# A change to a kernel

A Trainium2 kernel in Tile for eight cores. Each change is traced through the code before it is run; then its result is given, and at the end why.

## The inputs

From the reference program:

~~~python
D_MODEL = 2048
BATCH = 1
SEQ = 256
DEPTH = 1
CHUNK = 128
A_GROUPS = 8
A_WIDTH = 1024
A_GROUP_DIM = A_WIDTH // A_GROUPS
B_HEADS = 8
B_HEAD_DIM = 128
B_WIDTH = B_HEADS * B_HEAD_DIM
Q_BLOCK = 128
N_EXPERTS = 32
TOP_K = 4
D_EXPERT = 512
SWIGLU_LIMIT = 7.0
SWIGLU_ALPHA = 1.702
DEEPNORM_ALPHA = (2.0 * DEPTH) ** 0.25
DEEPNORM_BETA = (8.0 * DEPTH) ** -0.25
LN_EPS = 1e-5
NEG_INF = -1e30
IN_SPLITS = (A_WIDTH, 2 * A_WIDTH, 2 * A_WIDTH + B_WIDTH, 2 * A_WIDTH + 2 * B_WIDTH,
             2 * A_WIDTH + 3 * B_WIDTH, 2 * A_WIDTH + 3 * B_WIDTH + B_HEADS,
             2 * A_WIDTH + 3 * B_WIDTH + B_HEADS + D_MODEL)
IN_COLS = 2 * A_WIDTH + 3 * B_WIDTH + B_HEADS + 2 * D_MODEL
kernel_name = "hybrid_sgu_fox_moe_deepnorm_adaln"
_drawn_inputs = setup_float32
def setup_float32(seed: int = 0) -> dict:
    key = jax.random.key(0)
    ks = jax.random.split(key, 24)
    L, D, E, F = DEPTH, D_MODEL, N_EXPERTS, D_EXPERT
    def nrm(k, shape, scale):
        return jax.random.normal(k, shape, jnp.float32) * scale
    tril = jnp.tril(jnp.ones((CHUNK, CHUNK), jnp.float32))
    return {
        "x": nrm(ks[0], (BATCH, SEQ, D), 1.0),
        "c": nrm(ks[1], (BATCH, D), 1.0),
        "w_ada": nrm(ks[2], (L, D, 6 * D), 0.1 * D ** -0.5),
        "b_ada": nrm(ks[3], (L, 6 * D), 0.02),
        "w_in": nrm(ks[4], (L, D, IN_COLS), D ** -0.5),
        "b_f": 2.0 + nrm(ks[5], (L, B_HEADS), 0.5),
        "sgu_ln_g": 1.0 + nrm(ks[6], (L, A_GROUPS, A_GROUP_DIM), 0.02),
        "spatial_w": tril * nrm(ks[7], (L, A_GROUPS, CHUNK, CHUNK), CHUNK ** -0.5),
        "spatial_b": 1.0 + nrm(ks[8], (L, A_GROUPS, CHUNK), 0.02),
        "w_proj_a": nrm(ks[9], (L, A_WIDTH, D), A_WIDTH ** -0.5),
        "w_proj_b": nrm(ks[10], (L, B_WIDTH, D), B_WIDTH ** -0.5),
        "w_o": nrm(ks[11], (L, D, D), DEEPNORM_BETA * D ** -0.5),
        "ln1_g": 1.0 + nrm(ks[12], (L, D), 0.02),
        "ln1_b": nrm(ks[13], (L, D), 0.02),
        "router_w": nrm(ks[14], (L, D, E), D ** -0.5),
        "router_b": nrm(ks[15], (L, E), 0.01),
        "w_gate": nrm(ks[16], (L, E, D, F), D ** -0.5),
        "b_gate": nrm(ks[17], (L, E, F), 0.02),
        "w_up": nrm(ks[18], (L, E, D, F), D ** -0.5),
        "b_up": nrm(ks[19], (L, E, F), 0.02),
        "w_down": nrm(ks[20], (L, E, F, D), DEEPNORM_BETA * F ** -0.5),
        "b_down": nrm(ks[21], (L, E, D), 0.02),
        "ln2_g": 1.0 + nrm(ks[22], (L, D), 0.02),
        "ln2_b": nrm(ks[23], (L, D), 0.02),
    }
def setup_float32(seed=0):
    import zlib
    import numpy as np
    out = dict(_drawn_inputs(seed))
    spreads = {}
    factors = {'sgu_ln_g': 5.105,
     'spatial_b': 7.315,
     'router_b': 2.717,
     'b_gate': 8.0,
     'b_up': 8.0,
     'b_down': 6.401,
     'ln2_g': 2.831,
     'ln2_b': 2.879}
    for name, (base, spread) in spreads.items():
        noise = np.random.default_rng([zlib.crc32(name.encode()), seed]).standard_normal(out[name].shape)
        drawn = base * np.exp(spread * noise) if base else spread * noise
        out[name] = __import__('jax').numpy.asarray(drawn.astype(out[name].dtype))
    for name, factor in factors.items():
        out[name] = (out[name] * factor).astype(out[name].dtype)
    return out
def setup_inputs():
    return {k: jnp.asarray(v).astype(jnp.bfloat16) for k, v in setup_float32(0).items()}
~~~

## The kernel

This version passes the check below. Parts that the changes do not touch are left out, as marked.

~~~python
import contextlib
from concourse import mybir
import concourse.bass as bass
AX = ("core_a", "core_b", "hbm")
BF = mybir.dt.bfloat16
F32 = mybir.dt.float32
ALU = mybir.AluOpType
ACT = mybir.ActivationFunctionType
XAX = mybir.AxisListType.X
GROUPS = [list(range(8))]
ALPHA = 2.0 ** 0.25
EPS = 1e-5
C = 128
def input_shard_spec():
    return {
        "b_f": (None, AX),
        "sgu_ln_g": (None, AX, None),
        "spatial_w": (None, AX, None, None),
        "spatial_b": (None, AX, None),
        "w_proj_a": (None, None, AX),
        "w_proj_b": (None, None, AX),
        "w_o": (None, None, AX),
        "router_w": (None, AX, None),
        "w_gate": (None, AX, None, None),
        "b_gate": (None, AX, None),
        "w_up": (None, AX, None, None),
        "b_up": (None, AX, None),
        "w_down": (None, AX, None, None),
    }
def kernel(tc, ins, outs):
    nc = tc.nc
    V, A, G, T = nc.vector, nc.scalar, nc.gpsimd, nc.tensor
# ... lines 33 to 37 left out
    def load(dst, src, depth=None):
        depth = depth or depth_now[0]
        i = nc.sync.dma_start(out=dst, in_=src)
        if len(hist) >= depth:
            tc.add_manual_dep(
                i.ins, hist[-depth].ins.name,
                mybir.DependencyInfo(mybir.DependencyClass.Sync, mybir.DependencyReason.DATA),
                reason="keep the DMA queue shallow")
        hist.append(i)
        return i
    def small(dst, src):
        nc.sync.dma_start(out=dst, in_=src)
    with contextlib.ExitStack() as es:
        wp = es.enter_context(tc.sbuf_pool(name="wts", bufs=14))
        mp = es.enter_context(tc.sbuf_pool(name="mid", bufs=5))
        sp0 = es.enter_context(tc.sbuf_pool(name="one", bufs=1))
        pp = es.enter_context(tc.psum_pool(name="ps", bufs=8))
        es.enter_context(tc.manual_schedule(engines={mybir.EngineType.PE}))
        shared = {"t2": 4, "t1": 8, "o": 2, "keep": 1, "lnv": 1}
        tags = {}
        for n_ in ("th2", "g2n", "t1", "yT", "sq", "gg", "uu", "tg", "y2", "S", "SC"):
            tags[n_] = "t2"
        for n_ in ("vg", "uT", "yab", "ymix", "nlb", "pe0", "pe1", "mo", "yb", "yo", "fo", "P", "PT", "act", "o3", "snd"):
            tags[n_] = "t1"
        for n_ in ("condb", "gate", "o"):
            tags[n_] = "o"
        tags["axo"] = tags["x1a"] = "keep"
        tags["lnv"] = "lnv"
        class sp:
            @staticmethod
            def tile(shape, dt, name):
                tag = tags.get(name)
                if tag:
                    return sp0.tile(shape, dt, name=name, tag=tag, bufs=shared[tag])
                return sp0.tile(shape, dt, name=name)
        def bank(dt=F32):
            return pp.tile([128, 512 if dt == F32 else 1024], dt, name="bank", tag="bank")
        def wtile(shape, name):
            return wp.tile(shape, BF, name=name, tag="w")
        def mtile(shape, name):
            return mp.tile(shape, BF, name=name, tag="m")
        def ada_src(j):
            return ins["w_ada"][0, :, bass.ds(pid_sp * 256 + j * 2048, 256)].rearrange("(k p) f -> p k f", p=128)
        def win_src(col, n):
            return ins["w_in"][0, :, bass.ds(col, n)].rearrange("(k p) f -> p k f", p=128)
        def parts(dst, src, n=16, p=4):
            for i in range(p):
                load(dst[:, i * n // p:(i + 1) * n // p], src[:, i * n // p:(i + 1) * n // p])
        vecc = sp.tile([16, 128], BF, name="vecc")
        small(vecc[:], ins["c"][0, :].rearrange("(k p) -> k p", p=128))
        x = mtile([128, 2, 2048], "x")
        for tt in range(2):
            for h in range(2):
                load(x[:, tt, h * 1024:(h + 1) * 1024], ins["x"][0, tt * 128:(tt + 1) * 128, h * 1024:(h + 1) * 1024])
        bada = sp.tile([6, 256], BF, name="bada")
        small(bada[:], ins["b_ada"][0, :].rearrange("(j r) -> j r", j=6)[:, bass.ds(pid_sp * 256, 256)])
        ada = [None] * 6
        def load_ada(j):
            ada[j] = wtile([128, 16, 256], "ada%d" % j)
            parts(ada[j], ada_src(j))
        load_ada(0)
        load_ada(1)
        wg = []
        def load_g(ab):
            wg.append(wtile([128, 16, 256], "wg%d" % ab))
            parts(wg[ab], win_src(pid_sp * 256 + (5128, 7176)[ab], 256))
        load_g(0)
        wvf = wtile([128, 16, 129], "wvf")
        load(wvf[:, :, 128:129], win_src(pid_sp + 5120, 1))
        parts(wvf[:, :, 0:128], win_src(pid_sp * 128 + 4096, 128), p=2)
        bft = sp.tile([128, 1], BF, name="bft")
        small(bft[:], ins["b_f"][0, :].partition_broadcast(128))
        wkq = wtile([128, 2, 16, 128], "wkq")
        parts(wkq[:, 0], win_src(pid_sp * 128 + 3072, 128), p=2)
        parts(wkq[:, 1], win_src(pid_sp * 128 + 2048, 128), p=2)
        wau = wtile([128, 2, 16, 128], "wau")
        parts(wau[:, 0], win_src(pid_sp * 128 + 1024, 128), p=2)
        sw = sp.tile([128, 128], BF, name="sw")
        small(sw[:], ins["spatial_w"][0, 0])
        sb = sp.tile([128, 128], BF, name="sb")
        small(sb[:], ins["spatial_b"][0, 0].partition_broadcast(128))
        parts(wau[:, 1], win_src(pid_sp * 128, 128), p=2)
        vecs = sp.tile([65, 128], BF, name="vecs")
        small(vecs[0:16, :], ins["ln1_g"][0, :].rearrange("(k p) -> k p", p=128))
        small(vecs[16:32, :], ins["ln1_b"][0, :].rearrange("(k p) -> k p", p=128))
        small(vecs[32:48, :], ins["b_gate"][0].rearrange("e (f p) -> (e f) p", p=128))
        small(vecs[48:64, :], ins["b_up"][0].rearrange("e (f p) -> (e f) p", p=128))
        small(vecs[64:65, :], ins["sgu_ln_g"][0])
        load_g(1)
        wpr = wtile([128, 2, 8, 256], "wpr")
        parts(wpr[:, 1], ins["w_proj_b"][0].rearrange("(k p) f -> p k f", p=128), 8, 2)
        parts(wpr[:, 0], ins["w_proj_a"][0].rearrange("(k p) f -> p k f", p=128), 8, 2)
        rw = sp.tile([128, 2, 32], BF, name="rw")
        small(rw[:], ins["router_w"][0].rearrange("(m p) e -> p m e", p=128))
        rb = sp.tile([128, 32], BF, name="rb")
        small(rb[:], ins["router_b"][0].partition_broadcast(128))
        wo = wtile([128, 16, 256], "wo")
        parts(wo, ins["w_o"][0].rearrange("(k p) f -> p k f", p=128))
        for j in (2, 4, 3, 5):
            load_ada(j)
        bd = sp.tile([128, 512], BF, name="bd")
        for n in range(4):
            small(bd[32 * n:32 * n + 32, :], ins["b_down"][0, :, n * 512:(n + 1) * 512])
        def load_lnv(which):
            t = sp.tile([128, 2, 512], BF, name="lnv")
            for i, nm in enumerate((which + "_g", which + "_b")):
                small(t[:, i, :], ins[nm][0, :].rearrange("(c f) -> c f", c=4).unsqueeze(1).to_broadcast([4, 32, 512]))
            return t
        xT = mtile([128, 16, 256], "xT")
# ... lines 147 to 149 left out
        modf = sp.tile([128, 8, 2, 2], F32, name="modf")
        ABf = sp.tile([128, 8, 4], F32, name="ABf")
        abf = sp.tile([128, 8, 64], F32, name="abf")
        g2c = sp.tile([128, 8, 2], F32, name="g2c")
        lpf = sp.tile([128, 8, 70], F32, name="lpf")
        ident2 = sp.tile([128, 2, 256], BF, name="ident2")
        V.memset(ident2[:], 0.0)
        for tt in range(2):
            G.affine_select(out=ident2[:, tt, :], in_=ident2[:, tt, :], pattern=[[-1, 256]],
                            compare_op=ALU.not_equal, fill=1.0, base=tt * 128, channel_multiplier=1)
        ident = ident2[:, 0, 0:128]
        onesf = sp.tile([128, 128], F32, name="onesf")
        V.memset(onesf[:], 1.0)
        onesb = sp.tile([128, 128], BF, name="onesb")
# ... lines 164 to 168 left out
        U = sp.tile([128, 128], F32, name="U")
        G.affine_select(out=U[:], in_=onesf[:], pattern=[[1, 128]], compare_op=ALU.is_ge, fill=0.0,
                        base=0, channel_multiplier=-1)
        Ub = sp.tile([128, 128], BF, name="Ub")
        G.affine_select(out=Ub[:], in_=onesb[:], pattern=[[1, 128]], compare_op=ALU.is_ge, fill=0.0,
                        base=0, channel_multiplier=-1)
        Us = sp.tile([128, 128], BF, name="Us")
        G.affine_select(out=Us[:], in_=onesb[:], pattern=[[1, 128]], compare_op=ALU.is_gt, fill=0.0,
                        base=0, channel_multiplier=-1)
        Mneg = sp.tile([128, 128], BF, name="Mneg")
# ... lines 179 to 181 left out
        iof = sp.tile([128, C], F32, name="iof")
        G.iota(iof[:], pattern=[[1, C]], base=1, channel_multiplier=0, allow_small_or_imprecise_dtypes=True)
        epsr = sp.tile([1, 3], F32, name="epsr")
        V.memset(epsr[:], 0.0)
        V.memset(epsr[:, 1:2], EPS)
        nhalf = sp.tile([128, 2], F32, name="nhalf")
        V.memset(nhalf[:], -0.5)
        def rsqrt(dst, v, n):
            V.tensor_scalar(dst, v, EPS, None, ALU.add)
            G.tensor_tensor(dst, dst, nhalf[:, 0:n], ALU.pow)
        pv = bank(BF)
        T.transpose(pv[:, 0:16], vecc[:], ident[0:16, 0:16])
        cT_ = sp.tile([128, 16], F32, name="cT_")
        V.tensor_copy(cT_[:], pv[:, 0:16])
        th = sp.tile([128, 16], F32, name="th")
        A.activation(th[:], cT_[:], ACT.Tanh, scale=0.5)
        c2 = sp.tile([128, 16], F32, name="c2")
        V.tensor_scalar(c2[:], cT_[:], 0.5, None, ALU.mult)
        cond = sp.tile([128, 16], BF, name="cond")
# ... lines 201 to 212 left out
        bTt = sp.tile([128, 12], F32, name="bTt")
        V.tensor_copy(bTt[:], pvb[:, 0:12])
        bT = bTt[:].rearrange("p (m j) -> p j m", m=2)
        def mod_cols(pm, c, j):
            for m in range(2):
                for k in range(16):
                    T.matmul(pm[:, 2 * c + m:2 * c + m + 1], lhsT=ada[j][:, k, m * 128:(m + 1) * 128],
                             rhs=cond[:, k:k + 1], start=(k == 0), stop=(k == 15))
# ... lines 221 to 223 left out
        mod = sp.tile([128, 2, 2], F32, name="mod")
# ... lines 225 to 230 left out
        def warm(ap, n):
            pw_ = bank()
            for i in range(n):
                T.matmul(pw_[:, 0:256], lhsT=ident, rhs=ap, start=(i == 0), stop=(i == n - 1))
# ... lines 235 to 242 left out
        axo = sp.tile([128, 2, 256], F32, name="axo")
        vg = sp.tile([128, 2, 128], F32, name="vg")
        vb = sp.tile([128, 2, 128], BF, name="vb")
        fx = sp.tile([128, 2], F32, name="fx")
        def ztok(w, n):
            pz = bank()
            for tt in range(2):
                for k in range(16):
                    T.matmul(pz[:, tt * n:(tt + 1) * n], lhsT=hT[:, k, tt * 128:(tt + 1) * 128], rhs=w[:, k, :],
                             start=(k == 0), stop=(k == 15))
            return pz[:, 0:2 * n].rearrange("p (a f) -> p a f", a=2)
        def zT(w, cols, pz=None, off=0):
            pz = pz or bank()
            for i in range(off, off + cols // 128):
                for k in range(16):
                    T.matmul(pz[:, i * 256:(i + 1) * 256], lhsT=w[:, k, i * 128:(i + 1) * 128], rhs=hT[:, k, :],
                             start=(k == 0), stop=(k == 15))
            return pz
        qT = sp.tile([128, 256], BF, name="qT")
        kT = sp.tile([128, 256], BF, name="kT")
        uT = sp.tile([128, 256], F32, name="uT")
# ... lines 264 to 267 left out
        nab = sp.tile([128, 2], F32, name="nab")
        V.scalar_tensor_tensor(nab[:], fx[:], -1.0, fx[:], ALU.mult, ALU.min)
        en = sp.tile([128, 2], F32, name="en")
        A.activation(en[:], nab[:], ACT.Exp)
        ln = sp.tile([128, 2], F32, name="ln")
        A.activation(ln[:], en[:], ACT.Ln, bias=1.0)
        mn = sp.tile([128, 2], F32, name="mn")
        V.tensor_scalar(mn[:], fx[:], 0.0, None, ALU.min)
        nlf = sp.tile([128, 2], F32, name="nlf")
        V.tensor_tensor(nlf[:], ln[:], mn[:], ALU.subtract)
        nlb = sp.tile([128, 2, 128], F32, name="nlb")
        for tt in range(2):
# ... lines 280 to 294 left out
        P = sp.tile([128, 3, 128], BF, name="P")
        for qb, (pb, n) in enumerate(((ps, 128), (ps1, 256))):
            nmx = sp.tile([128, 1], F32, name="nmx%d" % qb)
            V.tensor_reduce(nmx[:], pb[:, 0:n], XAX, ALU.max, negate=True)
            pe = sp.tile([128, 256], F32, name="pe%d" % qb)
            sm = sp.tile([128, 1], F32, name="sm%d" % qb)
            A.activation(pe[:, 0:n], pb[:, 0:n], ACT.Exp, bias=nmx[:], accum_out=sm[:])
            ri = sp.tile([128, 1], F32, name="ri%d" % qb)
            V.reciprocal(ri[:], sm[:])
            V.tensor_scalar(P[:, qb:2 * qb + 1, :].rearrange("p a t -> p (a t)"), pe[:, 0:n], ri[:], None, ALU.mult)
        gate = sp.tile([128, 2, 2, 256], F32, name="gate")
        def gates(ab, pz):
            th2 = sp.tile([128, 512], F32, name="th2")
            A.activation(th2[:], pz[:], ACT.Tanh, scale=0.5)
            V.tensor_scalar(gate[:, ab].rearrange("p m t -> p (m t)"), th2[:], 0.5, 0.5, ALU.mult, ALU.add)
# ... lines 310 to 313 left out
        vT = sp.tile([128, 65], F32, name="vT")
        V.tensor_copy(vT[:], pv[:, 0:65])
        yab = sp.tile([128, 2, 256], BF, name="yab")
        vn = sp.tile([128, 2, 128], BF, name="vn")
        for tt in range(2):
            st = sp.tile([128, 6], F32, name="st%d" % tt)
            V.bn_stats(st[:], vg[:, tt, :])
            mv = sp.tile([128, 2], F32, name="mv%d" % tt)
            V.bn_aggr(mv[:], st[:])
            rs = sp.tile([128, 1], F32, name="rs%d" % tt)
# ... lines 324 to 327 left out
        wT = sp.tile([128, 128], BF, name="wT")
# ... lines 329 to 332 left out
        PT = sp.tile([128, 3, 128], BF, name="PT")
# ... lines 334 to 345 left out
        for tt in range(2):
            T.matmul(pmix[:, tt * 128:(tt + 1) * 128], lhsT=vn[:, tt, :], rhs=wT[:], start=True, stop=True)
        ymix = sp.tile([128, 2, 128], F32, name="ymix")
        for tt in range(2):
# ... lines 350 to 356 left out
        mo = sp.tile([128, 2, 256], BF, name="mo")
        pps = [bank() for m in range(2)]
        def proj(ab, m):
            for g in range(8):
                T.matmul(pps[m][:, ab * 256:(ab + 1) * 256], lhsT=wpr[:, ab, g, m * 128:(m + 1) * 128],
                         rhs=yabf[:, ab, g, :], start=(g == 0), stop=(g == 7))
        proj(1, 0)
        proj(1, 1)
        for m in range(2):
            proj(0, m)
            t1 = sp.tile([128, 2, 256], F32, name="t1")
# ... lines 368 to 371 left out
        yT = sp.tile([128, 2, 256], F32, name="yT")
        lp = sp.tile([128, 2, 35], F32, name="lp")
        yb = sp.tile([128, 2, 256], BF, name="yb")
        yo = sp.tile([128, 2, 2, 128], BF, name="yo")
        pmo = [bank() for m in range(2)]
        pm2 = bank()
        lno = sp.tile([128, 2, 2], F32, name="lno")
        V.tensor_copy(lno[:], vT[:, 0:32].rearrange("p (a k) -> p a k", a=2)[:, :, bass.ds(pid_v * 2, 2)])
        def mix(m, mk):
            for r in range(8):
                T.matmul(pmo[m][:, 0:256], lhsT=wo[:, 2 * r + mk, m * 128:(m + 1) * 128], rhs=mg[:, mk, r, :],
                         start=(mk == 0 and r == 0), stop=(mk == 1 and r == 7))
        def evac(m):
            V.scalar_tensor_tensor(yT[:, m, :], pmo[m][:, 0:256], g1[:, m:m + 1], axo[:, m, :], ALU.mult, ALU.add)
            V.tensor_copy(yb[:, m, :], yT[:, m, :])
        def send_y(m):
            pyt = bank(BF)
            for tt in range(2):
                T.transpose(pyt[:, tt * 128:(tt + 1) * 128], yb[:, m, tt * 128:(tt + 1) * 128], ident)
            V.tensor_copy(yo[:, m].rearrange("p a t -> p (a t)"), pyt[:, 0:256])
            for tt in range(2):
                sq = sp.tile([128, 128], BF, name="sq%d%d" % (m, tt))
                A.activation(sq[:], pyt[:, tt * 128:(tt + 1) * 128], ACT.Square, accum_out=lp[:, tt, 33 + m:34 + m])
            sem = (s4b, s4c)[m]
            i = cc.remote_dma_broadcast_einops(yf[:, m].rearrange("p r a j -> p r (a j)"), yo[:, m].rearrange("p a t -> p (a t)"),
                                               remote_sem=sem, repeat="R p f -> S p R f")
            cc.wait_inc(sem, i, acquire=[yf[:, m]])
# ... lines 399 to 403 left out
        g1 = sp.tile([128, 2], F32, name="g1")
# ... lines 405 to 409 left out
        sc2 = sp.tile([128, 2], F32, name="sc2")
        V.scalar_tensor_tensor(sc2[:], pm2[:, 4:6], 1.0, bT[:, 4, :], ALU.add, ALU.add)
        AB = sp.tile([128, 2, 2], F32, name="AB")
        V.tensor_tensor(AB[:], lno[:], sc2[:].unsqueeze(1).to_broadcast([128, 2, 2]), ALU.mult)
        abrw = sp.tile([128, 2, 2, 32], F32, name="abrw")
        arw = sp.tile([128, 2, 33], F32, name="arw")
# ... lines 416 to 420 left out
        for tt in range(2):
# ... lines 422 to 425 left out
        i1 = cc.remote_dma_broadcast_einops(lpf[:], lp[:].rearrange("p a f -> p (a f)"), remote_sem=s4a, repeat="R p f -> S p R f")
        cc.wait_inc(s4a, i1, acquire=[lpf[:]])
        mod_cols(pm2, 1, 3)
        V.tensor_tensor(AB[:, 1, :], AB[:, 1, :], pm2[:, 2:4], ALU.add)
# ... lines 430 to 436 left out
        abp = sp.tile([128, 64], F32, name="abp")
# ... lines 438 to 440 left out
        inc += cc.remote_dma_broadcast_einops(ABf[:], AB[:].rearrange("p a m -> p (a m)"),
                                              remote_sem=s1b, repeat="R p f -> S p R f")
        cc.wait_inc(s1b, inc, acquire=[ABf[:], abf[:]])
        first.close()
        wgt, wut, wdt = {}, {}, {}
        for e in range(4):
            depth_now[0] = 4 if e == 0 else 6
            for nm, d in (("w_gate", wgt), ("w_up", wut)):
                src = ins[nm][0, e].rearrange("(k p) f -> p k f", p=128)
                d[e] = []
                for h in range(2):
                    t = wtile([128, 8, 512], "%s%d%d" % (nm, e, h))
                    parts(t, src[:, 8 * h:8 * h + 8], 8)
                    d[e].append(t)
            src = ins["w_down"][0, e].rearrange("(k p) f -> p k f", p=128)
            wdt[e] = []
            for h in range(2):
                t = wtile([128, 2, 4, 512], "w_down%d%d" % (e, h))
                for j in range(2):
                    n = 2 * h + j
                    if (e, n) == (3, 3):
                        for c0 in (0, 256):
                            load(t[:, j, :, c0:c0 + 256], src[:, :, n * 512 + c0:n * 512 + c0 + 256])
                    else:
                        parts(t[:, j], src[:, :, n * 512:(n + 1) * 512], 4, 2)
                wdt[e].append(t)
        lnv1 = load_lnv("ln1")
        tot = sp.tile([128, 2, 35], F32, name="tot")
        V.tensor_reduce(tot[:].rearrange("p a f -> p (a f)"), lpf[:].rearrange("p r f -> p f r"), XAX, ALU.add)
        mu = sp.tile([128, 2], F32, name="mu")
        V.tensor_scalar(mu[:], tot[:, :, 32], 1.0 / 2048, None, ALU.mult)
        nmu = sp.tile([128, 2], F32, name="nmu")
        V.tensor_scalar(nmu[:], tot[:, :, 32], -1.0 / 2048, None, ALU.mult)
        m2 = sp.tile([128, 2], F32, name="m2")
        V.tensor_tensor(m2[:], mu[:], mu[:], ALU.mult)
        var = sp.tile([128, 2], F32, name="var")
        V.scalar_tensor_tensor(var[:], tot[:, :, 33], 1.0 / 2048, m2[:], ALU.mult, ALU.subtract)
        V.scalar_tensor_tensor(var[:], tot[:, :, 34], 1.0 / 2048, var[:], ALU.mult, ALU.add)
        rstd = sp.tile([128, 2], F32, name="rstd")
        rsqrt(rstd[:], var[:], 2)
        yn = mtile([128, 2, 2048], "yn")
        nmr = sp.tile([128, 1], F32, name="nmr")
        V.tensor_tensor(nmr[:], nmu[:, 1:2], rstd[:, 1:2], ALU.mult)
        def ynv(tt):
            return yn[:, tt, :].rearrange("p (r m j) -> p m r j", r=8, m=2), yf[:, :, :, tt, :]
        V.tensor_scalar(*ynv(0), mu[:, 0:1], rstd[:, 0:1], ALU.subtract, ALU.mult)
        for m in range(2):
            A.activation(ynv(1)[0][:, m], ynv(1)[1][:, m], ACT.Identity, bias=nmr[:], scale=rstd[:, 1:2])
        abs_ = sp.tile([128, 64], F32, name="abs")
        V.tensor_reduce(abs_[:], abf[:].rearrange("p r f -> p f r"), XAX, ALU.add)
        V.tensor_tensor(abs_[:, 32:64], abs_[:, 32:64], rb[:], ALU.add)
        lg = sp.tile([128, 2, 36], F32, name="lg")
        V.memset(lg[:], 3e38)
        t8 = sp.tile([128, 2, 8], F32, name="t8")
        rep = sp.tile([128, 2, 36], F32, name="rep")
        nm8 = sp.tile([128, 2], F32, name="nm8")
        ex = sp.tile([128, 2, 32], F32, name="ex")
        msk = sp.tile([128, 2, 32], F32, name="msk")
        sme = sp.tile([128, 2], F32, name="sme")
        cmb = sp.tile([128, 2, 32], F32, name="cmb")
        lt = sp.tile([128, 2, 32], F32, name="lt")
        for tt in range(2):
            V.scalar_tensor_tensor(lt[:, tt, :], abs_[:, 0:32], nmu[:, tt:tt + 1], tot[:, tt, 0:32], ALU.mult, ALU.add)
            V.scalar_tensor_tensor(lg[:, tt, 0:32], lt[:, tt, :], rstd[:, tt:tt + 1], abs_[:, 32:64], ALU.mult, ALU.add)
            V.max(t8[:, tt, :], lg[:, tt, 0:32])
        V.tensor_scalar(nm8[:], t8[:, :, 0], -1.0, None, ALU.mult)
        V.memset(t8[:, :, 4:8], 3e38)
        for tt in range(2):
            V.match_replace(rep[:, tt, :], t8[:, tt, :], lg[:, tt, :], -3e38)
            A.activation(ex[:, tt, :], lg[:, tt, 0:32], ACT.Exp, bias=nm8[:, tt:tt + 1])
        V.tensor_tensor(msk[:], rep[:, :, 0:32], lg[:, :, 0:32], ALU.not_equal)
        mlb = sp.tile([128, 2, 4], BF, name="mlb")
        V.tensor_copy(mlb[:], msk[:, :, bass.ds(pid_v * 4, 4)])
        ppos = bank()
        T.matmul(ppos[:, 0:4], lhsT=Us[:], rhs=mlb[:, 0, :], start=True, stop=True)
        T.matmul(ppos[:, 4:8], lhsT=onesb[:], rhs=mlb[:, 0, :], start=True, stop=False)
        T.matmul(ppos[:, 4:8], lhsT=Us[:], rhs=mlb[:, 1, :], start=False, stop=True)
        pos = sp.tile([128, 2, 4], F32, name="pos")
        V.scalar_tensor_tensor(pos[:], ppos[:, 0:8].rearrange("p (a e) -> p a e", a=2), 1.0, mlb[:], ALU.add, ALU.mult)
        S = sp.tile([128, 8, C], BF, name="S")
        for tt in range(2):
            V.tensor_tensor(S[:, 4 * tt:4 * tt + 4, :], iof[:].unsqueeze(1).to_broadcast([128, 4, C]),
                            pos[:, tt, :].unsqueeze(2).to_broadcast([128, 4, C]), ALU.is_equal)
        for tt in range(2):
            V.scalar_tensor_tensor(cmb[:, tt, :], ex[:, tt, :], 1.0, msk[:, tt, :], ALU.mult, ALU.mult,
                                   accum_out=sme[:, tt:tt + 1])
        rse = sp.tile([128, 2], F32, name="rse")
        V.reciprocal(rse[:], sme[:])
        cl = sp.tile([128, 2, 4], F32, name="cl")
        V.tensor_copy(cl[:], cmb[:, :, bass.ds(pid_v * 4, 4)])
        for tt in range(2):
            V.tensor_scalar(cl[:, tt, :], cl[:, tt, :], rse[:, tt:tt + 1], None, ALU.mult)
        xg = [mtile([128, 8, 4 * C], "xg%d" % h) for h in range(2)]
        for k in range(16):
            pg = bank()
            for tt in range(2):
                T.matmul(pg[:], lhsT=yn[:, tt, k * 128:(k + 1) * 128],
                         rhs=S[:, tt * 4:tt * 4 + 4, :].rearrange("p e s -> p (e s)"), start=(tt == 0), stop=(tt == 1))
            a_ap, b_ap = ABf[:, k // 2, k % 2:k % 2 + 1], ABf[:, k // 2, 2 + k % 2:3 + k % 2]
            dst = xg[k // 8][:, k % 8, :]
            if k % 2 == 0:
                A.activation(dst, pg[:], ACT.Identity, bias=b_ap, scale=a_ap)
            else:
                V.tensor_scalar(dst, pg[:], a_ap, b_ap, ALU.mult, ALU.add)
        bgu = vT[:, 32:64].rearrange("p (w e f) -> p w e f", w=2, e=4)
        bu1 = sp.tile([128, 4, 4], F32, name="bu1")
        V.tensor_scalar(bu1[:], bgu[:, 1], 1.0, None, ALU.add)
        def gate_half(e):
            gg = sp.tile([128, 4, C], F32, name="gg")
            tg = sp.tile([128, 4, C], F32, name="tg")
            for ft in range(4):
                pgu = bank()
                for k in range(16):
                    T.matmul(pgu[:, 0:C], lhsT=wgt[e][k // 8][:, k % 8, ft * 128:(ft + 1) * 128],
                             rhs=xg[k // 8][:, k % 8, e * C:(e + 1) * C], start=(k == 0), stop=(k == 15))
                V.tensor_scalar(gg[:, ft, :], pgu[:, 0:C], bgu[:, 0, e, ft:ft + 1], 7.0, ALU.add, ALU.min)
            for h in range(2):
                g_, t_ = (t[:, 2 * h:2 * h + 2, :].rearrange("p f s -> p (f s)") for t in (gg, tg))
                A.activation(t_, g_, ACT.Tanh, scale=0.851)
                V.scalar_tensor_tensor(t_, t_, 1.0, g_, ALU.add, ALU.mult)
            return tg
        def up_half(e, tg):
            uu = sp.tile([128, 4, C], F32, name="uu")
            act = sp.tile([128, 4, C], BF, name="act")
            for ft in range(4):
                pgu = bank()
                for k in range(16):
                    T.matmul(pgu[:, 0:C], lhsT=wut[e][k // 8][:, k % 8, ft * 128:(ft + 1) * 128],
                             rhs=xg[k // 8][:, k % 8, e * C:(e + 1) * C], start=(k == 0), stop=(k == 15))
                V.tensor_scalar(uu[:, ft, :], pgu[:, 0:C], bu1[:, e, ft:ft + 1], 8.0, ALU.add, ALU.min)
                V.scalar_tensor_tensor(act[:, ft, :], uu[:, ft, :], -6.0, tg[:, ft, :], ALU.max, ALU.mult)
            return act
        def down(act, wd, n):
            pd = bank()
            for ft in range(4):
                T.matmul(pd[:], lhsT=act[:, ft, :], rhs=wd[n // 2][:, n % 2, ft, :], start=(ft == 0), stop=(ft == 3))
            return pd
        def combine(e, o_ap, n, t2):
            pc = bank()
            b_ap = base[:, t2, n * 512:(n + 1) * 512]
            T.matmul(pc[:], lhsT=WT[:, e, t2, :], rhs=o_ap, start=True, stop=True)
            if e == 0:
                (V.tensor_copy if t2 else A.copy)(b_ap, pc[:])
            else:
                V.tensor_tensor(b_ap, pc[:], b_ap, ALU.add)
        rv = mtile([128, 4096], "rv")
        fin = mtile([128, 2, 8, 256], "fin")
        base = mtile([128, 2, 2048], "base")
        cc = es.enter_context(tc.collective(replica_groups=GROUPS, shared_outs=[rv[:], fin[:], g2c[:]], sems=8))
        mod_cols(pm2, 3, 5)
        g2o = sp.tile([128, 2], F32, name="g2o")
        V.scalar_tensor_tensor(g2o[:], pm2[:, 6:8], 1.0, bT[:, 5, :], ALU.add, ALU.add)
        inc = cc.remote_dma_broadcast_einops(g2c[:], g2o[:], remote_sem=cc.sems[7], repeat="R p f -> S p R f")
        cc.wait_inc(cc.sems[7], inc, acquire=[g2c[:]])
        g2d = sp0.tile([128, 16, 128], BF, name="g2d", tag="o", bufs=shared["o"])
        G.tensor_tensor(g2d[:], ident.unsqueeze(1).to_broadcast([128, 16, 128]),
                        g2c[:].rearrange("p r m -> p (r m)").unsqueeze(2).to_broadcast([128, 16, 128]), ALU.mult)
        act = up_half(0, gate_half(0))
        tg1 = gate_half(1)
        SC = sp.tile([128, 8, C], BF, name="SC")
        clh = sp.tile([128, 8], F32, name="clh")
        V.tensor_scalar(clh[:], cl[:].rearrange("p a e -> p (a e)"), 0.5, None, ALU.mult)
        V.tensor_tensor(SC[:], S[:], clh[:].unsqueeze(2).to_broadcast([128, 8, C]), ALU.mult)
        pwt = bank(BF)
        for e in range(4):
            for tt in range(2):
                T.transpose(pwt[:, e * 256 + tt * 128:e * 256 + (tt + 1) * 128], SC[:, tt * 4 + e, :], ident)
        WT = sp.tile([128, 4, 2, 128], BF, name="WT")
        for t2 in range(2):
            V.tensor_copy(WT[:, :, t2, :].rearrange("p e (s a) -> p e s a", a=16),
                          pwt[:].rearrange("p (e s t a) -> p t e s a", e=4, t=2, a=16)[:, t2])
        sel = sp.tile([128, 2, 32], BF, name="sel")
        V.tensor_copy(sel[:], ident2[:, :, bass.ds(pid_v * 32, 32)])
        px1 = bank()
        for c4 in range(4):
            for tt in range(2):
                T.matmul(px1[32 * c4:32 * c4 + 32, :], lhsT=sel[:, tt, :], rhs=yn[:, tt, c4 * 512:(c4 + 1) * 512],
                         start=(tt == 0), stop=(tt == 1), tile_position=(0, 32 * c4))
        cn = sp.tile([128, 2, 4, 32], BF, name="cn")
        for tt in range(2):
            V.tensor_scalar(cn[:, tt], cmb[:, tt, :].unsqueeze(1).to_broadcast([128, 4, 32]), rse[:, tt:tt + 1], None, ALU.mult)
        pcn = bank()
        for tt in range(2):
            T.matmul(pcn[:, 0:32], lhsT=cn[:, tt].rearrange("p n e -> p (n e)"), rhs=sel[:, tt, :], start=(tt == 0), stop=(tt == 1))
        cown = sp.tile([128, 32], BF, name="cown")
        V.tensor_copy(cown[:], pcn[:, 0:32])
        pgn = bank()
        for n in range(4):
            T.matmul(pgn[32 * n:32 * n + 32, :], lhsT=onesb[:, 0:32], rhs=g2d[:, 4 * n:4 * n + 4, :].rearrange("p a f -> p (a f)"),
                     start=True, stop=True, tile_position=(0, 32 * n))
        pbd = bank()
        for n in range(4):
            rows = slice(32 * n, 32 * n + 32)
            T.matmul(pbd[rows, :], lhsT=cown[rows, :], rhs=bd[rows, :], start=True, stop=True, tile_position=(32 * n, 32 * n))
        x1a = sp.tile([128, 512], F32, name="x1a")
        V.tensor_tensor(x1a[:], px1[:], lnv1[:, 0, :], ALU.mult)
        V.tensor_tensor(x1a[:], x1a[:], lnv1[:, 1, :], ALU.add)
        g2n = sp.tile([128, 512], F32, name="g2n")
        A.copy(g2n[:], pgn[:])
        V.tensor_tensor(g2n[:], pbd[:], g2n[:], ALU.mult)
        V.scalar_tensor_tensor(x1a[:], x1a[:], ALPHA, g2n[:], ALU.mult, ALU.add)
        lnv2 = load_lnv("ln2")
        g32 = sp.tile([128, 32], F32, name="g32")
        V.tensor_reduce(g32[:], ident.rearrange("p (c j) -> p j c", c=4), XAX, ALU.add)
        G4 = sp.tile([128, 128], F32, name="G4")
        V.tensor_scalar(G4[:].rearrange("p (c j) -> p c j", c=4), g32[:].unsqueeze(1).to_broadcast([128, 4, 32]),
                        0.25, None, ALU.mult)
        g2v = sp.tile([128, 2048], BF, name="g2v")
        for n in range(4):
            pg2 = bank()
            T.matmul(pg2[:], lhsT=onesb[:], rhs=g2d[:, 4 * n:4 * n + 4, :].rearrange("p a f -> p (a f)"), start=True, stop=True)
            A.copy(g2v[:, n * 512:(n + 1) * 512], pg2[:])
        prev = None
        for e in range(4):
            if e > 0:
                tg = tg1 if e == 1 else gate_half(e)
                for n in range(4):
                    for t2 in range(2):
                        combine(e - 1, prev[:, n * 512:(n + 1) * 512], n, t2)
                act = up_half(e, tg)
            if e < 3:
                prev = sp.tile([128, 2048], BF, name="o")
                for n in range(4):
                    pd = down(act, wdt[e], n)
                    V.tensor_tensor(prev[:, n * 512:(n + 1) * 512], pd[:], g2v[:, n * 512:(n + 1) * 512], ALU.mult)
        ra = sp.tile([128, 16], F32, name="ra")
        V.tensor_reduce(ra[:], ident.rearrange("p (r a) -> p a r", r=8), XAX, ALU.add)
        rsel = sp.tile([128, 2, 32], BF, name="rsel")
        V.memset(rsel[:], 0.0)
        for t2 in range(2):
            V.tensor_copy(rsel[:, t2, 16 * t2:16 * t2 + 16], ra[:])
        chunks = ((0, 512), (512, 512), (1024, 512), (1536, 256), (1792, 256))
        o3s = {}
        def last_down(c):
            c0, w = chunks[c]
            pd = bank()
            for ft in range(4):
                T.matmul(pd[:, 0:w], lhsT=act[:, ft, :], rhs=wdt[3][c0 // 1024][:, c0 // 512 % 2, ft, c0 % 512:c0 % 512 + w],
                         start=(ft == 0), stop=(ft == 3))
            o3s[c] = sp.tile([128, 512], BF, name="o3")
            V.tensor_tensor(o3s[c][:, 0:w], pd[:, 0:w], g2v[:, c0:c0 + w], ALU.mult)
        def last_combine(c):
            c0, w = chunks[c]
            snd = sp0.tile([128, 2, w], BF, name="snd", tag="t2", bufs=shared["t2"])
            for t2 in range(2):
                pc = bank()
                if t2 == 0:
                    T.matmul(pc[:, 0:w], lhsT=ident, rhs=base[:, t2, c0:c0 + w], start=True, stop=False)
                T.matmul(pc[:, 0:w], lhsT=WT[:, 3, t2, :], rhs=o3s[c][:, 0:w], start=(t2 == 1), stop=True)
                if t2 == 0:
                    A.copy(snd[:, t2, :], pc[:, 0:w])
                else:
                    V.tensor_tensor(snd[:, t2, :], pc[:, 0:w], base[:, t2, c0:c0 + w], ALU.add)
            dst = rv[:, 2 * c0:2 * c0 + 2 * w].rearrange("p (t f) -> p t f", t=2)
            inc = cc.remote_dma_broadcast_einops(dst, snd[:], remote_sem=cc.sems[c],
                                                 rearrange="R (S a) T f -> S (R a) T f", sizes={"a": 16})
            cc.wait_inc(cc.sems[c], inc, acquire=[dst])
        def last_sum(c):
            c0, w = chunks[c]
            n = c0 // 512
            for f0 in range(0, w, 256):
                dst = (pf, pf2)[(c0 + f0) // 256 % 2]
                for t2 in range(2):
                    r0 = 2 * c0 + t2 * w + f0
                    T.matmul(dst[32 * n:32 * n + 32, 0:256], lhsT=rsel[:, t2, :], rhs=rv[:, r0:r0 + 256],
                             start=(t2 == 0), stop=(t2 == 1), tile_position=(0, 32 * n))
        pf = bank()
        pf2 = bank()
# ... lines 709 to 718 left out
        pst = bank()
        T.matmul(pst[:, 0:3], lhsT=onesf[0:1, :], rhs=epsr[:], start=True, stop=False)
        for c in range(5):
            last_sum(c)
        y2 = sp.tile([128, 512], F32, name="y2")
        st2 = sp.tile([128, 2, 6], F32, name="st2")
        for h in range(2):
            cs = slice(256 * h, 256 * h + 256)
            V.tensor_tensor(y2[:, cs], (pf, pf2)[h][:, 0:256], x1a[:, cs], ALU.add)
            V.bn_stats(st2[:, h, :], y2[:, cs])
        mv2 = sp.tile([128, 3], F32, name="mv2")
        V.bn_aggr(mv2[:, 0:2], st2[:])
        V.scalar_tensor_tensor(mv2[:, 1:2], mv2[:, 0:1], mv2[:, 0:1], mv2[:, 1:2], ALU.mult, ALU.add)
        V.tensor_scalar(mv2[:, 2:3], mv2[:, 0:1], -1.0, None, ALU.mult)
        T.matmul(pst[:, 0:3], lhsT=G4[:], rhs=mv2[:], start=False, stop=True)
        ms = sp.tile([128, 3], F32, name="ms")
        V.tensor_copy(ms[:], pst[:, 0:3])
        v2 = sp.tile([128, 1], F32, name="v2")
        V.scalar_tensor_tensor(v2[:], ms[:, 0:1], ms[:, 2:3], ms[:, 1:2], ALU.mult, ALU.add)
        r2 = sp.tile([128, 1], F32, name="r2")
        G.tensor_tensor(r2[:], v2[:], nhalf[:, 0:1], ALU.pow)
        fo = sp.tile([128, 2, 256], BF, name="fo")
        for h in range(2):
            cs = slice(256 * h, 256 * h + 256)
            V.scalar_tensor_tensor(y2[:, cs], y2[:, cs], ms[:, 0:1], lnv2[:, 0, cs], ALU.subtract, ALU.mult)
        for h in range(2):
            V.scalar_tensor_tensor(fo[:, h], y2[:, h * 256:(h + 1) * 256], r2[:], lnv2[:, 1, h * 256:(h + 1) * 256],
                                   ALU.mult, ALU.add)
            inc = cc.remote_dma_broadcast_einops(fin[:, h], fo[:, h], remote_sem=cc.sems[5 + h], repeat="R p f -> S p R f")
            cc.wait_inc(cc.sems[5 + h], inc, acquire=[fin[:, h]])
            for c4 in range(4):
                c0 = c4 * 512 + h * 256
                (nc.sync if c4 % 2 else nc.scalar).dma_start(
                    out=out[0, :, c0:c0 + 256].rearrange("(r t) f -> t r f", r=8),
                    in_=fin[32 * c4:32 * c4 + 32, h])
~~~

## The check

Each version is built for the chip and then run in the instruction-level simulator with its race detector on. The run must end, and the outputs must be finite and agree with the reference within bounds. A version can fail by a data race, a semaphore race, a deadlock, NaN or inf, wrong values, a read of memory that it has not written, or a refusal by the build. The simulator fills memory that was never written with NaN and refuses most reads of bytes that still belong to an earlier tile. Tile gives a tile its slot at its first write; tiles of one tag take their slots in the order in which the code first writes them, while other ready work may be reordered; a deadlock over slots is found when the kernel is built.

## Change 1, to the kernel above

~~~diff
--- before.py
+++ after.py
@@ -7,10 +7,11 @@
 ALU = mybir.AluOpType
 ACT = mybir.ActivationFunctionType
 XAX = mybir.AxisListType.X
+ENG = (mybir.EngineType.PE, mybir.EngineType.Activation, mybir.EngineType.DVE)
 GROUPS = [list(range(8))]
 ALPHA = 2.0 ** 0.25
 EPS = 1e-5
-C = 128
+C = 112
 def input_shard_spec():
     return {
         "b_f": (None, AX),
@@ -48,18 +49,18 @@
     def small(dst, src):
         nc.sync.dma_start(out=dst, in_=src)
     with contextlib.ExitStack() as es:
-        wp = es.enter_context(tc.sbuf_pool(name="wts", bufs=14))
-        mp = es.enter_context(tc.sbuf_pool(name="mid", bufs=5))
+        wp = es.enter_context(tc.sbuf_pool(name="wts", bufs=13))
+        mp = es.enter_context(tc.sbuf_pool(name="mid", bufs=6))
         sp0 = es.enter_context(tc.sbuf_pool(name="one", bufs=1))
         pp = es.enter_context(tc.psum_pool(name="ps", bufs=8))
         es.enter_context(tc.manual_schedule(engines={mybir.EngineType.PE}))
         shared = {"t2": 4, "t1": 8, "o": 2, "keep": 1, "lnv": 1}
         tags = {}
-        for n_ in ("th2", "g2n", "t1", "yT", "sq", "gg", "uu", "tg", "y2", "S", "SC"):
+        for n_ in ("og", "actv", "th2", "g2n", "t1", "yT", "sq", "gg", "uu", "tg", "y2", "S", "SC"):
             tags[n_] = "t2"
-        for n_ in ("vg", "uT", "yab", "ymix", "nlb", "pe0", "pe1", "mo", "yb", "yo", "fo", "P", "PT", "act", "o3", "snd"):
+        for n_ in ("perm", "tgo", "vg", "uT", "yab", "ymix", "nlb", "pe0", "pe1", "mo", "yb", "yo", "fo", "P", "PT", "act", "o3", "snd"):
             tags[n_] = "t1"
-        for n_ in ("condb", "gate", "o"):
+        for n_ in ("lpf", "gate", "o"):
             tags[n_] = "o"
         tags["axo"] = tags["x1a"] = "keep"
         tags["lnv"] = "lnv"
@@ -534,14 +535,14 @@
         for k in range(16):
             pg = bank()
             for tt in range(2):
-                T.matmul(pg[:], lhsT=yn[:, tt, k * 128:(k + 1) * 128],
+                T.matmul(pg[:, 0:4 * C], lhsT=yn[:, tt, k * 128:(k + 1) * 128],
                          rhs=S[:, tt * 4:tt * 4 + 4, :].rearrange("p e s -> p (e s)"), start=(tt == 0), stop=(tt == 1))
             a_ap, b_ap = ABf[:, k // 2, k % 2:k % 2 + 1], ABf[:, k // 2, 2 + k % 2:3 + k % 2]
             dst = xg[k // 8][:, k % 8, :]
             if k % 2 == 0:
-                A.activation(dst, pg[:], ACT.Identity, bias=b_ap, scale=a_ap)
+                A.activation(dst, pg[:, 0:4 * C], ACT.Identity, bias=b_ap, scale=a_ap)
             else:
-                V.tensor_scalar(dst, pg[:], a_ap, b_ap, ALU.mult, ALU.add)
+                V.tensor_scalar(dst, pg[:, 0:4 * C], a_ap, b_ap, ALU.mult, ALU.add)
         bgu = vT[:, 32:64].rearrange("p (w e f) -> p w e f", w=2, e=4)
         bu1 = sp.tile([128, 4, 4], F32, name="bu1")
         V.tensor_scalar(bu1[:], bgu[:, 1], 1.0, None, ALU.add)
@@ -573,12 +574,12 @@
         def down(act, wd, n):
             pd = bank()
             for ft in range(4):
-                T.matmul(pd[:], lhsT=act[:, ft, :], rhs=wd[n // 2][:, n % 2, ft, :], start=(ft == 0), stop=(ft == 3))
+                T.matmul(pd[0:C], lhsT=act[:, ft, :], rhs=wd[n // 2][:, n % 2, ft, :], start=(ft == 0), stop=(ft == 3))
             return pd
         def combine(e, o_ap, n, t2):
             pc = bank()
             b_ap = base[:, t2, n * 512:(n + 1) * 512]
-            T.matmul(pc[:], lhsT=WT[:, e, t2, :], rhs=o_ap, start=True, stop=True)
+            T.matmul(pc[:], lhsT=WT[0:C, e, t2, :], rhs=o_ap, start=True, stop=True)
             if e == 0:
                 (V.tensor_copy if t2 else A.copy)(b_ap, pc[:])
             else:
@@ -597,6 +598,14 @@
                         g2c[:].rearrange("p r m -> p (r m)").unsqueeze(2).to_broadcast([128, 16, 128]), ALU.mult)
         act = up_half(0, gate_half(0))
         tg1 = gate_half(1)
+        mxp = sp.tile([128, 1], BF, name="mxp")
+        V.tensor_reduce(mxp[:], pos[:].rearrange("p a e -> p (a e)"), XAX, ALU.max)
+        pmx = bank(BF)
+        T.transpose(pmx[0:1, 0:128], mxp[:], ident)
+        mxi = sp.tile([1, 1], mybir.dt.int32, name="mxi")
+        V.tensor_reduce(mxi[:], pmx[0:1, 0:128], XAX, ALU.max)
+        clo = sp.tile([128, 2, 4], BF, name="clo")
+        V.scalar_tensor_tensor(clo[:], pos[:], C + 0.5, cl[:], ALU.is_gt, ALU.mult)
         SC = sp.tile([128, 8, C], BF, name="SC")
         clh = sp.tile([128, 8], F32, name="clh")
         V.tensor_scalar(clh[:], cl[:].rearrange("p a e -> p (a e)"), 0.5, None, ALU.mult)
@@ -604,11 +613,11 @@
         pwt = bank(BF)
         for e in range(4):
             for tt in range(2):
-                T.transpose(pwt[:, e * 256 + tt * 128:e * 256 + (tt + 1) * 128], SC[:, tt * 4 + e, :], ident)
+                T.transpose(pwt[0:C, e * 256 + tt * 128:e * 256 + (tt + 1) * 128], SC[:, tt * 4 + e, :], ident)
         WT = sp.tile([128, 4, 2, 128], BF, name="WT")
         for t2 in range(2):
-            V.tensor_copy(WT[:, :, t2, :].rearrange("p e (s a) -> p e s a", a=16),
-                          pwt[:].rearrange("p (e s t a) -> p t e s a", e=4, t=2, a=16)[:, t2])
+            V.tensor_copy(WT[0:C, :, t2, :].rearrange("p e (s a) -> p e s a", a=16),
+                          pwt[0:C].rearrange("p (e s t a) -> p t e s a", e=4, t=2, a=16)[:, t2])
         sel = sp.tile([128, 2, 32], BF, name="sel")
         V.tensor_copy(sel[:], ident2[:, :, bass.ds(pid_v * 32, 32)])
         px1 = bank()
@@ -650,19 +659,76 @@
             pg2 = bank()
             T.matmul(pg2[:], lhsT=onesb[:], rhs=g2d[:, 4 * n:4 * n + 4, :].rearrange("p a f -> p (a f)"), start=True, stop=True)
             A.copy(g2v[:, n * 512:(n + 1) * 512], pg2[:])
+        def overflow():
+            hall = wtile([128, 16, 256], "hall")
+            for k in range(16):
+                ph = bank(BF)
+                for tt in range(2):
+                    T.transpose(ph[:, tt * 128:(tt + 1) * 128], yn[:, tt, k * 128:(k + 1) * 128], ident)
+                V.tensor_scalar(hall[:, k, :].rearrange("p (t s a) -> p t s a", t=2, a=16),
+                                ph[:, 0:256].rearrange("p (s t a) -> p t s a", t=2, a=16),
+                                ABf[:, k // 2, k % 2:k % 2 + 1], ABf[:, k // 2, 2 + k % 2:3 + k % 2], ALU.mult, ALU.add)
+            pcl = bank()
+            idp = ident2[:].rearrange("p u (s t a) -> p u t s a", t=2, a=16)
+            perm = sp.tile([128, 2, 2, 128], BF, name="perm")
+            V.tensor_copy(perm[:].rearrange("p u t (s a) -> p u t s a", a=16), idp)
+            for t2 in range(2):
+                for tt in range(2):
+                    T.matmul(pcl[:, 4 * t2:4 * t2 + 4], lhsT=perm[:, tt, t2, :], rhs=clo[:, tt, :], start=(tt == 0), stop=(tt == 1))
+            wts = sp.tile([128, 2, 4], F32, name="wts")
+            V.tensor_scalar(wts[:].rearrange("p t e -> p (t e)"), pcl[:, 0:8], 0.5, None, ALU.mult)
+            ws = [wtile([128, 8, 512], "ovw%d" % i) for i in range(6)]
+            for e in range(4):
+                for i, nm in enumerate(("w_gate", "w_up")):
+                    src = ins[nm][0, e].rearrange("(k p) f -> p k f", p=128)
+                    for h in range(2):
+                        A.dma_start(out=ws[2 * i + h][:], in_=src[:, 8 * h:8 * h + 8])
+                src = ins["w_down"][0, e].rearrange("(k p) f -> p k f", p=128)
+                for h in range(2):
+                    for j in range(2):
+                        A.dma_start(out=ws[4 + h][:, 4 * j:4 * j + 4], in_=src[:, :, (2 * h + j) * 512:(2 * h + j + 1) * 512])
+                actv = sp.tile([128, 4, 256], BF, name="actv")
+                for ft in range(4):
+                    pgu = bank()
+                    for i in range(2):
+                        for k in range(16):
+                            T.matmul(pgu[:, i * 256:(i + 1) * 256], lhsT=ws[2 * i + k // 8][:, k % 8, ft * 128:(ft + 1) * 128],
+                                     rhs=hall[:, k, :], start=(k == 0), stop=(k == 15))
+                    gg = sp.tile([128, 4, 128], F32, name="gg")
+                    gu = gg[:].rearrange("p (i f) s -> p i (f s)", i=2)
+                    V.tensor_scalar(gu[:, 0], pgu[:, 0:256], bgu[:, 0, e, ft:ft + 1], 7.0, ALU.add, ALU.min)
+                    V.tensor_scalar(gu[:, 1], pgu[:, 256:512], bu1[:, e, ft:ft + 1], 8.0, ALU.add, ALU.min)
+                    tgo = sp.tile([128, 256], F32, name="tgo")
+                    A.activation(tgo[:], gu[:, 0], ACT.Tanh, scale=0.851)
+                    V.scalar_tensor_tensor(tgo[:], tgo[:], 1.0, gu[:, 0], ALU.add, ALU.mult)
+                    V.scalar_tensor_tensor(actv[:, ft, :], gu[:, 1], -6.0, tgo[:], ALU.max, ALU.mult)
+                for n in range(4):
+                    cols = slice(n * 512, (n + 1) * 512)
+                    for t2 in range(2):
+                        pd = bank()
+                        for ft in range(4):
+                            T.matmul(pd[:], lhsT=actv[:, ft, t2 * 128:(t2 + 1) * 128],
+                                     rhs=ws[4 + n // 2][:, 4 * (n % 2) + ft, :], start=(ft == 0), stop=(ft == 3))
+                        og = sp.tile([128, 512], F32, name="og")
+                        V.scalar_tensor_tensor(og[:], pd[:], wts[:, t2, e:e + 1], g2v[:, cols], ALU.mult, ALU.mult)
+                        V.tensor_tensor(base[:, t2, cols], og[:], base[:, t2, cols], ALU.add)
+        load_max = nc.values_load(mxi[0:1, 0:1], engines=ENG, min_val=0, max_val=256)
         prev = None
         for e in range(4):
             if e > 0:
                 tg = tg1 if e == 1 else gate_half(e)
                 for n in range(4):
                     for t2 in range(2):
-                        combine(e - 1, prev[:, n * 512:(n + 1) * 512], n, t2)
+                        combine(e - 1, prev[0:C, n * 512:(n + 1) * 512], n, t2)
+                if e == 3:
+                    with tc.If(load_max > C):
+                        overflow()
                 act = up_half(e, tg)
             if e < 3:
                 prev = sp.tile([128, 2048], BF, name="o")
                 for n in range(4):
                     pd = down(act, wdt[e], n)
-                    V.tensor_tensor(prev[:, n * 512:(n + 1) * 512], pd[:], g2v[:, n * 512:(n + 1) * 512], ALU.mult)
+                    V.tensor_tensor(prev[0:C, n * 512:(n + 1) * 512], pd[0:C], g2v[0:C, n * 512:(n + 1) * 512], ALU.mult)
         ra = sp.tile([128, 16], F32, name="ra")
         V.tensor_reduce(ra[:], ident.rearrange("p (r a) -> p a r", r=8), XAX, ALU.add)
         rsel = sp.tile([128, 2, 32], BF, name="rsel")
@@ -675,10 +741,10 @@
             c0, w = chunks[c]
             pd = bank()
             for ft in range(4):
-                T.matmul(pd[:, 0:w], lhsT=act[:, ft, :], rhs=wdt[3][c0 // 1024][:, c0 // 512 % 2, ft, c0 % 512:c0 % 512 + w],
+                T.matmul(pd[0:C, 0:w], lhsT=act[:, ft, :], rhs=wdt[3][c0 // 1024][:, c0 // 512 % 2, ft, c0 % 512:c0 % 512 + w],
                          start=(ft == 0), stop=(ft == 3))
             o3s[c] = sp.tile([128, 512], BF, name="o3")
-            V.tensor_tensor(o3s[c][:, 0:w], pd[:, 0:w], g2v[:, c0:c0 + w], ALU.mult)
+            V.tensor_tensor(o3s[c][0:C, 0:w], pd[0:C, 0:w], g2v[0:C, c0:c0 + w], ALU.mult)
         def last_combine(c):
             c0, w = chunks[c]
             snd = sp0.tile([128, 2, w], BF, name="snd", tag="t2", bufs=shared["t2"])
@@ -686,7 +752,7 @@
                 pc = bank()
                 if t2 == 0:
                     T.matmul(pc[:, 0:w], lhsT=ident, rhs=base[:, t2, c0:c0 + w], start=True, stop=False)
-                T.matmul(pc[:, 0:w], lhsT=WT[:, 3, t2, :], rhs=o3s[c][:, 0:w], start=(t2 == 1), stop=True)
+                T.matmul(pc[:, 0:w], lhsT=WT[0:C, 3, t2, :], rhs=o3s[c][0:C, 0:w], start=(t2 == 1), stop=True)
                 if t2 == 0:
                     A.copy(snd[:, t2, :], pc[:, 0:w])
                 else:
~~~

### Trace

1. Hunks in order.
   - `ENG` names PE, Activation and DVE. `C` falls from 128 to 112.
   - Pool "wts" goes from 14 to 13 slots, and "mid" from 5 to 6.
   - Tags: `og` and `actv` join t2 (4 slots), `perm` and `tgo` join t1 (8), and `lpf` replaces `condb` under o (2).
   - `pg`, `pd`, `WT`, `prev`, `o3s` and `pwt` are cut to 4*C columns or 0:C rows.
   - New tiles `mxp`, `pmx`, `mxi` and `clo` find the largest load and the overflow weights.
   - `overflow()` runs under `tc.If(load_max > C)` before `up_half(3)`.

2. Narrowed shapes. `iof` holds 1..112, and `S` is [128,8,112]. The gather writes `pg[:, 0:448]` and reads the same 448 columns into `xg` rows of 4*C = 448. `T.transpose(pwt[0:C, ...], SC[:, tt*4+e, :], ident)` turns [128,112] into [112,128]. Is any row from 112 to 127 read unwritten? `pd[0:C]`, `prev[0:C]` and `o3s[c][0:C]` are the writes. `combine` gets `prev[0:C, ...]` with `WT[0:C, e, t2, :]`, and `last_combine` uses `WT[0:C, 3, ...]` with `o3s[c][0:C, ...]`. Every reader stops at row 112, and all start at partition 0.

3. Largest load. `pos` holds 0 or position+1, at most 256, and bf16 holds integers to 256 exactly. `mxp` is [128,1]. Its transpose gives 128 two-byte elements in row 0, an even contiguous run as the Trainium skill's PSUM page wants. `mxi` is the int32 maximum of that row on VectorE. Both reductions are maxima, so no sum is held in bf16. The declared range 0..256 covers the value.

4. Token split. A token with position 1..112 matches `iof`. A token at 113 or above matches nothing in `S`, and `clo` (`pos > 112.5`, times `cl`) is nonzero only there. No token is counted twice or dropped. `cl` is already multiplied by `rse` when `clo` reads it.

5. Mid pool. `yn` is now read inside `overflow()`, at e == 3, instead of ending at `px1`. Live then: `yn`, `xg0`, `xg1`, `rv`, `fin`, `base`. That is six tiles, and the old five slots would have left `base` waiting on `yn` while `overflow()` needs both. The new count is six, so `base` is first written at e = 1 without needing `yn` released. The tiles on left-out lines serve the earlier phase, which gains a slot.

6. Weight pool. Early tiles: ada0, ada1, wg0, wvf, wkq, wau, wg1, wpr, wo and four more ada, 13 in all, which fit 13 slots. Expert tiles number 24. Expert 0 needs early tiles finished, and no PE work up to `mod_cols(pm2, 3, 5)` reads an expert tile, so slots return. By the If, the live ones are `wut[3]` (2) and `wdt[3]` (2). `wgt[3]` ended in `gate_half(3)`. `hall` and six `ovw` add 7, giving 11 of 13. `hall` is first written after all 24 in code, and those loads wait on earlier experts only.

   Space for this pair is neutral: both pools have 8192-byte slots (16*256*2 and 2*2048*2).

7. Tag o. `lpf` is 8*70*4 = 2240 bytes in a 4096-byte slot. Could it fight `gate`, `g2d` or the `o` tiles? `lpf` and `gate` take the two slots. `lpf` is last read by the reduction to `tot`, after `wait_inc(s4a, ...)`. `g2d` is written after that, and the three `o` tiles rotate after `g2d` and `gate` are finished. `o2` needs `o0` released, which `combine(0, ...)` does at e = 1. `lpf`'s own slot is saved. Whether a `condb` tile still exists is decided on lines left out, so no total can be formed.

8. Tags t2 and t1 in the branch. `tg` of expert 3 stays live across the If, since `up_half(3)` reads it. Inside: `actv` one, `gg` one, `og` one. That makes four of four. `gg` for ft = 1 waits for either a free slot or the end of ft = 0, whose readers precede it in code. At e = 1 inside the branch, the first new `gg` waits at most on finished `og` tiles. There is no circle. `actv` is 4*256*2 = 2048 bytes and `og` 2048, equal to `th2`. `perm` and `tgo` are 1024 each in t1, equal to `vg`.

9. Token order inside `overflow()`. `ph` columns are (s t a), and `hall` stores (t s a): token s*32+t*16+a goes to t*128+s*16+a. `perm[p, tt, t2, s*16+a]` is 1 where s*32+t2*16+a = tt*128+p, so `pcl` rows have that same order. `WT` uses the same split, hence `base[:, t2]` agrees. The `idp` read has four free dimensions (u, t, s, a) with partition apart. The SBUF page of the Trainium skill speaks of a 4-D tensor layout, so the pattern fits.

10. Accumulation. `pcl` runs columns 0:4 to the end, then 4:8. `pgu` runs 0:256, then 256:512. The second `start` clears bits, not data, by the Trainium skill's PSUM rules, and the first group is already complete. `og` takes one PSUM input, `pd`. The 0.5 in `wts` matches `clh`, since `tgo` carries the (tanh+1) doubling. The down-projection bias goes through `cown` for all tokens.

11. Addressing of `ws`. Down weights: `ws[4+h][:, 4*j:4*j+4]` holds columns (2h+j)*512, read as `ws[4+n//2][:, 4*(n%2)+ft, :]`. For n = 3 that is ws[5], index 4+ft, written by h = 1, j = 1. Reloads at e = 1..3 overwrite tiles whose PE readers Tile tracks.

12. The branch. The instructions inside are PE, VectorE, ScalarE and DMAs issued from ScalarE, exactly the engines of `ENG`. No remote transfer is inside, so cores may branch differently without a peer waiting. PE banks open at the If: `pf`, `pf2` and `pst` are written later, and earlier ones are evacuated. `base` is complete for experts 0..2 before the branch and is read by `last_combine` after it.

13. Weighing. No fault follows from the printed lines. The riskiest new access is `yn` read at e == 3 while `base` is live, closed by `bufs=6`. What stays open is the space total and the builder's treatment of the If under the manual PE schedule. The forecast is a pass.

Verdict before the run: it passes the check (chance of passing: 76 in 100).

### Result

The version deadlocked.

~~~text
concourse.bass_interp.DeadlockException: Deadlock detected!
Tile gg_2158 (needed by I-2035, BassTileConditionalBlock from kernel.py::724) is waiting for a slot of tag 't2' of pool 'one' (bufs=4); only 1 of that tag's slots is held (by tg_1934), but this control-flow block can't start until as many are free as its body uses.
If the tiles on a line above must be live at the same time, raise bufs= for their tag or give some of them another tag.
Core 0, ins I-3051, InstMatmult from kernel.py::569 deadlocked waiting for instruction I-3041, InstMatmult from kernel.py::710 to start in instruction I-3051
Core 0, ins I-3051, InstMatmult from kernel.py::569 deadlocked waiting for instruction I-2035, BassTileConditionalBlock from kernel.py::724 to start in instruction I-3051
Core 0, ins I-3052, InstMatmult from kernel.py::569 deadlocked waiting for instruction I-3041, InstMatmult from kernel.py::710 to start in instruction I-3052
Core 0, ins I-3052, InstMatmult from kernel.py::569 deadlocked waiting for instruction I-3051, InstMatmult from kernel.py::569 to start in instruction I-3052
Core 0, ins I-3053, InstMatmult from kernel.py::569 deadlocked waiting for instruction I-3052, InstMatmult from kernel.py::569 to start in instruction I-3053
Core 0, ins I-3055, InstMatmult from kernel.py::569 deadlocked waiting for instruction I-3041, InstMatmult from /op
~~~

## Trying a fix

The message says that `gg_2158`, inside the conditional block I-2035 (line 724), needs tag `t2` with four slots, of which `tg_1934` holds one. That `tg` comes from `gate_half(3)` before the If and is read by `up_half(3)` after it, so three slots are free. The block starts only when as many are free as its body uses. The body creates 4 `actv`, 16 `gg` and 32 `og` tiles, which likely counts as all four slots. Line 569 in `up_half(3)`, I-3051, waits for the block and for its matmul at line 710. Step 8 counted one live tile of each name instead. The added allocations inside the loops of `overflow()` set this off. The body must need at most three slots. One reused `actv`, `gg` and `og` supply that without space; moving the If behind `up_half(3)` would hold `act` in t1.

~~~diff
--- before.py
+++ after.py
@@ -679,4 +679,7 @@
             V.tensor_scalar(wts[:].rearrange("p t e -> p (t e)"), pcl[:, 0:8], 0.5, None, ALU.mult)
             ws = [wtile([128, 8, 512], "ovw%d" % i) for i in range(6)]
+            actv = sp.tile([128, 4, 256], BF, name="actv")
+            gg = sp.tile([128, 4, 128], F32, name="gg")
+            og = sp.tile([128, 512], F32, name="og")
             for e in range(4):
                 for i, nm in enumerate(("w_gate", "w_up")):
@@ -688,5 +691,4 @@
                     for j in range(2):
                         A.dma_start(out=ws[4 + h][:, 4 * j:4 * j + 4], in_=src[:, :, (2 * h + j) * 512:(2 * h + j + 1) * 512])
-                actv = sp.tile([128, 4, 256], BF, name="actv")
                 for ft in range(4):
                     pgu = bank()
@@ -695,5 +697,4 @@
                             T.matmul(pgu[:, i * 256:(i + 1) * 256], lhsT=ws[2 * i + k // 8][:, k % 8, ft * 128:(ft + 1) * 128],
                                      rhs=hall[:, k, :], start=(k == 0), stop=(k == 15))
-                    gg = sp.tile([128, 4, 128], F32, name="gg")
                     gu = gg[:].rearrange("p (i f) s -> p i (f s)", i=2)
                     V.tensor_scalar(gu[:, 0], pgu[:, 0:256], bgu[:, 0, e, ft:ft + 1], 7.0, ALU.add, ALU.min)
@@ -710,5 +711,4 @@
                             T.matmul(pd[:], lhsT=actv[:, ft, t2 * 128:(t2 + 1) * 128],
                                      rhs=ws[4 + n // 2][:, 4 * (n % 2) + ft, :], start=(ft == 0), stop=(ft == 3))
-                        og = sp.tile([128, 512], F32, name="og")
                         V.scalar_tensor_tensor(og[:], pd[:], wts[:, t2, e:e + 1], g2v[:, cols], ALU.mult, ALU.mult)
                         V.tensor_tensor(base[:, t2, cols], og[:], base[:, t2, cols], ALU.add)
~~~

The body now has exactly three t2 tiles, beside the one held by `tg`, so four slots suffice. No space is added, and Tile orders each rewrite after the previous readers, as it does for `ws`. Other tags have room: seven weight tiles join four live ones in 13 slots, and t1 and the banks should be empty at the If. The remaining risks are a fault in the branch that this one hid and the left-out lines. Chance of passing: 82 in 100.

The patched version was refused by the build.

~~~text
ValueError: tc.If if_I-2035: instruction I-5571 in arm block tile_context_88_test_kernel_if_I-2035_false executes on engine SP, but the condition value is only available on Activation, DVE, PE — engines without the condition value skip the If's arms entirely, so this work would never execute and anything synchronizing with it would deadlock at the join. Make the condition value available on SP (e.g. values_load(..., engines=...) or alloc_registers(..., engines=...) that include it), or move this work out of the If.
~~~

### A second try, on top of the first

The slot deadlock of the first try is gone, and a second fault that it hid now shows. The refusal concerns the If of I-2035: instruction I-5571, in its false arm, executes on SP, but the condition value exists only on Activation, DVE and PE. No printed line puts work in a false arm, and the body of `overflow()` issues its DMAs from ScalarE, so I-5571 is likely bookkeeping added at the join for counts that only the true arm produces. The change set this off with its `ENG` tuple, which is passed to `values_load`; step 12 checked only the instructions written in the body. SP must receive the value too, so that it enters the same arm. None of the source work in the branch is issued on SP. `ENG` has no other printed use.

~~~diff
--- before.py
+++ after.py
@@ -8,5 +8,5 @@
 ACT = mybir.ActivationFunctionType
 XAX = mybir.AxisListType.X
-ENG = (mybir.EngineType.PE, mybir.EngineType.Activation, mybir.EngineType.DVE)
+ENG = (mybir.EngineType.PE, mybir.EngineType.Activation, mybir.EngineType.DVE, mybir.EngineType.SP)
 GROUPS = [list(range(8))]
 ALPHA = 2.0 ** 0.25
~~~

With SP in `ENG`, the instruction named by the message has its condition value, and SP takes the same arm as the other three engines. SP now meets the If between its earlier weight loads and the final stores; those loads need nothing from after the If, so no circle should form. No space is added. The remaining risks are another engine with added work in an arm, and a fault in the run itself, which no version has reached. Chance of passing: 77 in 100.

The patched version passed the check.

The run confirms that reused `actv`, `gg` and `og` tiles plus SP in `ENG` pass together; it was not run on a chip. The patch cures both faults, and gives up the rotation of `actv`, `gg` and `og` inside the branch. The printed result does not show whether any core took the branch. "The body must need at most three slots" holds only while `tg` spans the If; the block above `gate_half(3)` would avoid that. "Which no version has reached" is false: the kernel above passed.

## Why change 1 failed

The slot rule is in the first message: a block claims its body's slots before it starts, and a holder whose last reader has to wait for the block cannot release one. Before the change no printed line put a conditional there, so tiles took slots one at a time.

The second rule is in the refusal: every engine with an instruction in either arm, including one that no printed line writes, needs the condition value.

On a chip. The build stops while the instructions are being ordered, so no program exists and nothing reaches a chip.

The trace in hindsight. Step 8 went wrong. It saw that `tg` "stays live across the If", then counted "`actv` one, `gg` one, `og` one. That makes four of four" and concluded "There is no circle". It assumed that the block takes slots one by one as its tiles are written, as straight-line code does, where three more would indeed fit. The loops of the body make 52 tiles of `t2`, and the message shows that the body used all four slots, while `tg` held one for a reader behind the block. A full tag alone is no fault: in the patched version the body's three tiles and `tg` fill it as well, and that passes.

Step 12 looked only at the instructions written in the body when it called them "exactly the engines of `ENG`"; the false arm also had work on SP. Step 13's "No fault follows from the printed lines" rests on step 8's count and falls with it. Step 6's statement that expert loads "wait on earlier experts only" is loose: the first ones wait on early weight tiles. The patched version keeps the block where the change put it.

To carry over. When a conditional block that allocates tiles is added, check for each tag that the slots its body claims are free at its start without any tile whose last reader stands after the block. A body that makes its tiles in loops may use more slots than it has tiles alive together. Give the condition value to each engine that may have work in either arm, not only to those that the body names.
